# A change to a kernel

A Trainium2 kernel in raw Bass. Each change is traced through the code before it is run; then its result is given, and at the end why.

## The inputs

From the reference program:

~~~python
D_MODEL = 1024
BATCH = 1
SEQ = 256
DEPTH = 2
DEC_BATCH = 8
DEC_SEQ = 1
PAST_LEN = 256
PAGE_SIZE = 128
N_A_LAYERS = DEPTH // 2
N_B_LAYERS = DEPTH - N_A_LAYERS
N_DENSE = (DEPTH + 1) // 2
N_MOE = DEPTH // 2
GLA_HEADS = 4
GLA_KEY_DIM = D_MODEL // 2
GLA_VAL_DIM = D_MODEL
GLA_DK = GLA_KEY_DIM // GLA_HEADS
GLA_DV = GLA_VAL_DIM // GLA_HEADS
GLA_GATE_RANK = 16
GLA_GATE_NORM = 16.0
GLA_CHUNK = 64
GLA_IN_DIM = 2 * GLA_KEY_DIM + 2 * GLA_VAL_DIM + GLA_GATE_RANK
SB_HEADS = 16
SB_HEAD_DIM = D_MODEL // SB_HEADS
SB_QBLOCK = 128
SB_BIAS_INIT = -7.0
D_FF = 2816
N_EXPERTS = 8
TOP_K = 2
D_FF_EXPERT = 3584
EPS = 1e-6
kernel_name = "yoco_gla_stickbreaking_adaln_decoder_step"
~~~

The reference program's inputs, by name, type and shape:

~~~text
x_prompt: float32 [1, 256, 1024]
x_sample: float32 [8, 1, 1024]
cache_k: float32 [20, 128, 16, 64]
cache_v: float32 [20, 128, 16, 64]
state_gla: float32 [1, 8, 4, 128, 256]
page_table: int32 [8, 2]
c_prompt: float32 [1, 1024]
c_sample: float32 [8, 1024]
ada_w: float32 [2, 1024, 6144]
ada_b: float32 [2, 6144]
norm_mix: float32 [2, 1024]
norm_ffn: float32 [2, 1024]
gla_w_in: float32 [1, 1024, 3088]
gla_w_gate2: float32 [1, 16, 512]
gla_b_gate: float32 [1, 512]
gla_norm: float32 [1, 256]
gla_w_out: float32 [1, 1024, 1024]
kv_norm: float32 [1024]
kv_ada_w: float32 [1024, 2048]
kv_ada_b: float32 [2048]
kv_w: float32 [1024, 2048]
sb_w_q: float32 [1, 1024, 1024]
sb_b: float32 [1, 16]
sb_w_out: float32 [1, 1024, 1024]
ffn_w_gate_up: float32 [1, 1024, 5632]
ffn_w_down: float32 [1, 2816, 1024]
moe_w_router: float32 [1, 1024, 8]
moe_b_router: float32 [1, 8]
moe_w_gate_up: float32 [1, 8, 1024, 7168]
moe_w_down: float32 [1, 8, 3584, 1024]
final_norm: float32 [1024]
final_ada_w: float32 [1024, 2048]
final_ada_b: float32 [2048]
~~~

## The kernel

This version passes the check below. Parts that the changes do not touch are left out, as marked.

~~~python
from contextlib import ExitStack
import concourse.bass as bass
from concourse import mybir
ALU = mybir.AluOpType
ACT = mybir.ActivationFunctionType
AX = mybir.AxisListType
F32 = mybir.dt.float32
F32R = mybir.dt.float32r
U32 = mybir.dt.uint32
I32 = mybir.dt.int32
P = 128
D = 1024
KC = D // P
# ... lines 14 to 16 left out
TT = 3
TOK = [P, P, NB]
NC9 = 1 + NB
STRIP = 32
# ... lines 21 to 27 left out
FF, FE, NE = 2816, 3584, 8
# ... lines 29 to 39 left out
CAP = 96
ROUNDS = 3
OUT = D // (ROUNDS + 1)
ROUNDS_AT = (3, 3, 2, 3, 3, 3, 3, 2)
CAP_AT = [STRIP * r for r in ROUNDS_AT]
LIGHT = [p for p in range(len(ROUNDS_AT)) if ROUNDS_AT[p] == 2]
E_RING = 6
TILE = 4096
MIX0, FFN0, MIX1, KV, FFN1, FINAL = range(6)
# ... lines 49 to 52 left out
ROOT_NO = {MIX0: 0, FFN0: 1, MIX1: 2, FFN1: 3, FINAL: 4}
SHIFT = {MIX0: 0, FFN0: 24, KV: 96, MIX1: 48, FFN1: 72, FINAL: 112}
SCALE = {MIX0: 8, FFN0: 32, KV: 104, MIX1: 56, FFN1: 80, FINAL: 120}
GAIN = {MIX0: 0, FFN0: 16, KV: 32, MIX1: 8, FFN1: 24, FINAL: 40}
GATE = {MIX0: 16, FFN0: 40, MIX1: 64, FFN1: 88}
GLA_GAIN, GLA_BIAS, VEC_B = 48, 50, 54
ADA_PARTS = ([(0,), (2,), (1,), (3,), (4,), (5,), (6, 7, 8, 9), (10, 11, 16, 17), (12, 13, 14, 15), (24, 25, 26, 27),
              (18, 19, 20, 21), (22,), (23,), (28, 29, 30, 31)])
PART_BANKS = (0, 1, 0, 1, 2, 3, 2, 4, 5, 4, 6, 7, 6, 2)
PART_OF = [part for part, blocks in enumerate(ADA_PARTS) for _ in blocks]
FIRST_OF = [PART_OF.index(part) for part in PART_OF]
LAST_OF = [FIRST_OF[i] + len(ADA_PARTS[PART_OF[i]]) - 1 for i in range(len(PART_OF))]
BESIDE_STATES = {1: 8, 3: 9}
# ... lines 66 to 70 left out
ADA_NEEDED = {m: parts_before(n) for m, n in {MIX0: 4, FFN0: 10, MIX1: 18, KV: 22, FFN1: 26, FINAL: 32}.items()}
# ... lines 72 to 87 left out
LAST_IN = [max(n for n, s in enumerate(SLOT_AT) if s == slot) for slot in OLD_SLOTS]
# ... lines 89 to 91 left out
DOWN_CHUNKS = (4, 4, 4, 4, 3, 3, 3, 3)
PER_E = UP_TILES + len(DOWN_CHUNKS)
# ... lines 94 to 99 stand in the diff
SAMPLES_AT = 18
WORK = 13 * 1024 + 96
WORK3 = WORK - 3 * P - SH
SPLIT = [t for t in STREAM if t[0] not in ("k_cache", "v_cache", "ada")]
UNIT_AT = {t: 4 * n for n, t in enumerate(SPLIT)}
# ... lines 105 to 123 left out
def build(nc, A, O, cap=CAP):
    y_prompt, y_sample, k_prompt, v_prompt, gla_prompt, k_sample, v_sample, gla_sample = O
    ctx = ExitStack()
    with ctx:
# ... lines 128 to 143 left out
        mod = sb("mod", [P, P, NC9])
        gain = sb("gain", [P, 6, KC, NC9])
# ... lines 146 to 154 left out
        ident = sb("ident", [P, P])
        ones = sb("ones", [P, P])
        neg_after = sb("neg_after", [P, P])
        before = sb("before", [P, P])
# ... lines 159 to 167 left out
        psum = ctx.enter_context(nc.psum_tensor("psum", [P, 8 * 512], F32))
        pb = [psum[:, i * 512:(i + 1) * 512] for i in range(8)]
# ... lines 170 to 265 left out
        size_key = st_sb(stage, "size_key", [P, NE])
# ... lines 267 to 273 left out
        is_at = st_sb(stage, "is_at", [P, NE, NE])
        by_pair = st_sb(stage, "by_pair", [P, NE, NE])
# ... lines 276 to 284 left out
        h_tok = st_sb(stage, "h_tok", [P, TT, D])
# ... lines 286 to 288 left out
        token_r = st_sb(stage, "token_r", [P, TT, 2], F32R)
        row_from = st_sb(stage, "row_from", [P, NE], U32)
        x_tok = st_sb(stage, "x_tok", [P, 2, D])
# ... lines 292 to 294 left out
        picks = st_sb(routing, "picks", [P, NE * TT, CAP], F32R)
# ... lines 296 to 298 left out
        xe = st_sb(gathered, "xe", [P, KC, CAP])
# ... lines 300 to 309 left out
        last_kept = y_g[0:KC, 0:3 * P]
# ... lines 311 to 322 left out
        S = {}
# ... lines 324 to 427 left out
        def rows(w, lo, n, c0=0, c1=D):
            return w[lo:lo + n * P, c0:c1].rearrange("(k p) c -> p k c", p=P)
        @block.sync
        def _(eng):
# ... lines 432 to 493 left out
                    eng.dma_start(cols8(dst), rows(w, 0, KC, c, c + 512)).then_inc(landing, 16)
# ... lines 495 to 502 stand in the diff
                eng.dma_start(to, src).then_inc(e_loaded[j], 16)
# ... lines 504 to 513 left out
        def _(eng):
            eng.memset(ones[:], 1.0).then_inc(S["consts"], 1)
            eng.memset(ident[:], 0.0).then_inc(S["consts"], 1)
# ... lines 517 to 537 left out
            for g in range(STRIPS):
                lo = g * STRIP
                eng.tensor_copy(of_sample[lo:lo + STRIP, :], ident[lo:lo + STRIP, lo + STRIP - NB:lo + STRIP]).then_inc(S["consts"], 1)
# ... lines 541 to 573 left out
            eng.tensor_copy(ident_r[:], ident[:]).then_inc(S["att_consts"], 1)
# ... lines 575 to 577 left out
            for g in range(STRIPS):
                lo, at0 = g * STRIP, g % 2 * 2 + g // 2
                eng.wait_ge(S["att_consts"], 4 + 2 * g)
                eng.tensor_copy(own[lo:lo + STRIP, :],
                                ident[lo:lo + STRIP, lo + g % 2 * 8:lo + g % 2 * 8 + 8]).then_inc(S["att_consts"], 1)
# ... lines 583 to 596 left out
            for t, outs in ((0, (k_prompt, v_prompt)), (1, (k_prompt, v_prompt)), (2, (k_sample, v_sample))):
                for s, o in enumerate(outs):
                    flat = o.rearrange("b s h d -> (b s) (h d)")
                    lo = t * P if t < 2 else 0
                    eng.dma_start(flat[lo:lo + TOK[t], :],
                                  kvtok[0:TOK[t], t, s * D:(s + 1) * D]).then_inc(S["kv_stored"], 16)
            def expert_rows(e):
# ... lines 604 to 615 stand in the diff
                    expert_rows(e)
            with eng.Else():
                for t in range(TT):
                    eng.wait_ge(S["y_kept"], 2 * t + 2)
                    dst_y = (y_prompt[0, t * P:(t + 1) * P, :] if t < 2 else y_sample.rearrange("b s d -> (b s) d"))
                    eng.dma_start(dst_y, ytok[0:TOK[t], t, :]).then_inc(S["y_stored"], 16)
# ... lines 622 to 627 left out
        def _(eng):
# ... lines 629 to 643 left out
            def ada_turn(i):
                if i != LAST_OF[i]:
                    return
                part = PART_OF[i]
                eng.wait_ge(S["ada_copied"], part + 1)
                for j in range(4):
                    last = eng.transpose(part_bank(i)[:, j * P:(j + 1) * P], ada_row[:, part % 2, j * P:(j + 1) * P], ident[:])
                last.then_inc(S["ada_turned"], 1)
# ... lines 652 to 661 left out
            def ada_whole(i):
                landed(eng, "ada", i)
                ada_strips(i, 0)
                ada_strips(i, 1)
            def ada_behind(m):
                eng.wait_ge(S["ada_kept"], parts_before(BEHIND_SUMS[m][0]))
# ... lines 668 to 672 left out
            def ada(lo, hi, ends=False):
                for u in range(lo, hi):
                    i, j = u // 4, u % 4
                    if j == 0 and i >= 1 and i in ADA_STARTS:
                        eng.wait_ge(S["ada_kept"], parts_before(i))
                    elif j == 0 and i >= 2 and i == FIRST_OF[i]:
                        eng.wait_ge(S["ada_kept"], parts_before(i - 1))
# ... lines 680 to 691 left out
            eng.transpose(pb[4][:, P:P + VEC_B], h[0:VEC_B, 1, 0:P], ident[0:VEC_B, 0:VEC_B]).then_inc(S["vec_turned"], 1)
# ... lines 693 to 704 left out
            eng.wait_ge(S["ada_kept"], 1)
# ... lines 706 to 714 left out
            eng.wait_ge(S["ada_kept"], 2)
# ... lines 716 to 719 left out
            def free_bank(n):
                if n >= 4:
                    who, value = empt[n - 4]
                    eng.wait_ge(S[who], value)
# ... lines 724 to 727 left out
            def project(kind, n_tiles, m, first=0, then=None):
                for i in range(first, n_tiles):
                    for js in ((0, 1, 2), (3,)) if i == 0 and m in (IN_FFN, IN_Q) else ((0,), (1,), (2,), (3,)):
# ... lines 731 to 733 left out
                        for k in range(KC):
                            if i == 0 and 0 in js:
                                if k == 0 and m in SHORT_IN:
                                    eng.wait_ge(S["hsl_ready"], SHORT_IN.index(m) + 1)
# ... lines 738 to 874 left out
            eng.wait_ge(S["ada_kept"], parts_before(10))
# ... lines 876 to 882 left out
            for i in range(11):
                if i in BESIDE_UP:
                    eng.wait_ge(S["ada_kept"], parts_before(BESIDE_UP[i]))
# ... lines 886 to 916 left out
            eng.wait_ge(S["ada_kept"], parts_before(22))
# ... lines 918 to 920 left out
            def behind_kv(i):
                if i in TURN_AFTER:
                    if TURN_AFTER[i] == 0:
                        eng.wait_ge(S["ada_kept"], parts_before(22))
# ... lines 925 to 1018 left out
            project("sb_out", 2, IN_SB_OUT)
            sum_squares(FFN1)
            eng.wait_ge(S["kept_dve"], empt[-1][1])
            eng.wait_ge(S["ada_kept"], parts_before(28))
            ada_whole(28)
            ada_whole(29)
            def turn_h(i):
                t, a = i // 2, i % 2
                if i >= 2:
                    eng.wait_ge(S["h_tok_kept"], i - 1)
                for j in range(4):
                    last = eng.transpose(pb[6 + i % 2][0:TOK[t], j * P:(j + 1) * P], h[:, 4 * a + j, t * P:t * P + TOK[t]], ident[:])
                last.then_inc(S["h_tok_turned"], 1)
            eng.wait_ge(S["hs_ready"], FFN1 + 1)
            for k in range(KC):
                eng.wait_ge(S["h_ready"], LONG_NO[FFN1] * KC + k + 1)
                last = eng.matmul(pb[4][0:NE, 0:T], w_router[:, k, :], h[:, k, :], start=k == 0, stop=k == KC - 1)
            last.then_inc(S["logits_done"], 1)
            ada_turn(28)
            ada_turn(29)
            eng.wait_ge(S["lg_kept"], 1)
            for t in range(TT):
                last = eng.transpose(pb[5][0:TOK[t], t * NE:(t + 1) * NE], lg8[:, t * P:t * P + TOK[t]], ident[0:NE, 0:NE])
            last.then_inc(S["lg_turned"], 1)
            for i in range(2 * TT):
                turn_h(i)
            eng.wait_ge(S["gates_ready"], 1)
            for t in range(TT):
                n = TOK[t]
                to = pb[5][0:n, t * NE:(t + 1) * NE]
                eng.matmul(to, before[0:n, 0:n], chosen[0:n, t, :], start=True, stop=t == 0)
                for s in range(t):
                    eng.matmul(to, ones[:, 0:n], chosen[:, s, :], start=False, stop=s == t - 1)
            for t in range(TT):
                n = TOK[t]
                last = eng.matmul(pb[5][:, TT * NE:(TT + 1) * NE], ones[0:n, :], chosen[0:n, t, :], start=t == 0, stop=t == 2)
            last.then_inc(S["count_done"], 1)
            ada_whole(30)
            def find(e, bank):
                for t in range(TT):
                    last = eng.matmul(bank[0:CAP, 2 * e:2 * e + 2], picks[0:TOK[t], e * TT + t, :], token_r[0:TOK[t], t, :],
# ... lines 1060 to 1082 stand in the diff
                            last = eng.transpose(pb[bank0 + a][:, k * CAP:k * CAP + n], xe_rows[0:n, (4 * a + k) * P:(4 * a + k + 1) * P],
                                                 ident[0:n, 0:n])
                        last.then_inc(S["xe_turned"], 1)
                def up_rounds(outs, tokens, j, k, width, first, stop, behind=None):
                    pieces = expert_cols(j, k, 0, 4 * width).rearrange("p (c s i) -> p c s i", c=4, s=4)
                    for r in ((0, 2, 1) if behind else range(len(outs))):
                        if behind and r == 1:
                            eng.wait_ge(S["y_e_kept"], behind)
# ... lines 1091 to 1105 left out
                def light_rounds(outs, tokens, j, k, width, first, stop):
# ... lines 1107 to 1109 left out
                            last = eng.matmul(outs[r][s * STRIP:(s + 1) * STRIP, :], tokens[:, s % 2 * STRIP:(s % 2 + 1) * STRIP], w,
                                              start=first and r == 0, stop=stop, skip_group_check=True)
# ... lines 1112 to 1125 stand in the diff
                    for e in range(NE):
                        for t in range(TT):
                            n = TOK[t]
                            last = eng.matmul(pb[5][0:CAP, e:e + 1], picks[0:n, e * TT + t, :].bitcast(F32), gate_tok[0:n, t, e:e + 1],
                                              start=t == 0, stop=t == TT - 1)
                    last.then_inc(S["weights_found"], 1)
# ... lines 1132 to 1137 stand in the diff
                        last = eng.matmul(pb[TOKEN_BANKS[0][k // 4]][:, k % 4 * P:(k % 4 + 1) * P], ident[0:KC, k:k + 1].to_broadcast([KC, P]),
                                          last_kept[:, n * P:(n + 1) * P], start=True, stop=True)
                    last.then_inc(S["row_spread"], 1)
                def place_tokens(e, p):
                    n = CAP_AT[p]
# ... lines 1143 to 1148 stand in the diff
                            last = eng.matmul(pb[TOKEN_BANKS[t][c]], place[0:n, p % 2, t * P:(t + 1) * P],
                                              y_of[p][0:n, c * 512:(c + 1) * 512], start=p == PLACED_IN[e][0], stop=p == PLACED_IN[e][-1])
# ... lines 1151 to 1159 left out
                def last_samples():
                    n = CAP_AT[-1]
                    eng.wait_ge(S["y_e_kept"], NE + 1)
# ... lines 1163 to 1166 left out
                def last_tokens(t):
                    n = CAP_AT[-1]
                    eng.wait_ge(S["x_final"], 3 + t)
                    eng.wait_ge(S["y_g_kept"], 2)
                    for c in range(2):
# ... lines 1172 to 1181 stand in the diff
                    for j in range(PER_E):
                        if j < UP_TILES:
                            half, s, tile = j // (2 * HALF_TILES), j % (2 * HALF_TILES) // HALF_TILES, j % HALF_TILES
                            if j == 0 and e == LIGHT[0] + 1:
                                eng.wait_ge(S["samples_added"], 1)
                            if tile == 0 and s == 0 and e + half >= 1:
                                eng.wait_ge(S["e_silu"], 2 * e + half)
                            if tile == 0 and s == 1 and e + half >= 1:
                                eng.wait_ge(S["gate_up_kept"], 2 * e + half)
                            if tile == 0 and s == 1 and e + half == 0:
                                eng.wait_ge(S["rows_placed"], 6)
                            expert_landed(eng, e, j)
                            width = HALVES[half][1]
                            outs = [pb[ROUNDS_AT[e] * s + r][:, 0:width] for r in range(ROUNDS_AT[e])]
                            for n in range(2):
                                k = 2 * tile + n
                                last = up_rounds(outs, xe[:, k, :], j, n, width, k == 0, k == KC - 1,
                                                 behind=e if j == 0 and n == 0 and e == LIGHT[0] + 1 else None)
                        else:
# ... lines 1201 to 1203 left out
                            if i == 0 and e >= 1:
                                eng.wait_ge(S["y_e_kept"], e)
# ... lines 1206 to 1208 left out
                            for k in range(DOWN_CHUNKS[i]):
                                c = sum(DOWN_CHUNKS[:i]) + k
                                if e in LIGHT:
                                    last = light_rounds(down_outs(e), at[:, c, :], j, k, OUT, c == 0, c == FEC - 1)
                                else:
                                    last = rounds(down_outs(e), at[:, c, :], j, k, OUT, c == 0, c == FEC - 1, opens=(0, 2))
                        last.then_inc(S["tile_used"], 1)
# ... lines 1216 to 1225 stand in the diff
                            if j == PLACE_AT[p]:
                                place_tokens(e, p)
                        if e in LIGHT and j == SAMPLES_AT:
# ... lines 1229 to 1235 left out
                for k in range(KC):
# ... lines 1237 to 1243 stand in the diff
                    last = eng.transpose(pb[4][0:NE, t * P:t * P + n], logit[0:n, t, :], ident[0:n, 0:n])
# ... lines 1245 to 1292 left out
        def _(eng):
            steps = [0]
            def link(ins):
                steps[0] += 1
                ins.then_inc(S["act_step"], 1)
                eng.wait_ge(S["act_step"], steps[0])
            def split(m, late=False):
# ... lines 1300 to 1307 left out
                if kind == "gla_out" and i == 0 and m % UNITS in S_UNITS:
                    eng.wait_ge(S[f"s0_moved{S0 + 2 * S_UNITS.index(m % UNITS)}"], 32)
                eng.copy(unit(w_hi, kind, m, ks), quarter(slot(kind, i), kind, m % 4, ks)).then_inc(S["hi_ready"], 1)
# ... lines 1311 to 1317 left out
            eng.copy(c_pad[:, :, 0:NC9], pb[5][:, 0:P].rearrange("p (k c) -> p k c", c=16)[:, :, 0:NC9]).then_inc(S["c_kept"], 1)
            def ada_copy(i):
# ... lines 1320 to 1325 left out
                eng.copy(ada_row[:, part % 2, :], part_bank(i)).then_inc(S["ada_copied"], 1)
# ... lines 1327 to 1343 left out
            def high_part(k):
# ... lines 1345 to 1347 left out
                eng.activation(hh[:, k, 0:TP], x_scaled[:, k, 0:TP], ACT.Identity, bias=mod[:, SHIFT[MIX0] + k, 0:1],
                               scale=gain[:, MIX0, k, 0:1]).then_inc(S["hh_ready"], 1)
# ... lines 1350 to 1355 left out
            eng.copy(hh[:, :, TP:T], h[:, :, TP:T]).then_inc(S["hsh_ready"], 1)
# ... lines 1357 to 1362 left out
            def norm(m, splits=True, during=(), after=None):
# ... lines 1364 to 1376 left out
                if m in SHORT:
                    eng.wait_ge(S["hs_ready"], m + 1)
                    eng.copy(hh[:, :, TP:T], h[:, :, TP:T]).then_inc(S["hsh_ready"], 1)
                    for k in range(KC):
                        eng.wait_ge(S["scaled"], m * KC + k + 1)
                        eng.activation(hh[:, k, 0:TP], h[:, k, 0:TP], ACT.Identity,
                                       bias=mod[:, SHIFT[m] + k, 0:1]).then_inc(S["hh_ready"], 1)
# ... lines 1384 to 1388 left out
                for k in range(KC + 1):
                    if k < KC:
                        eng.wait_ge(S["scaled"], m * KC + k + 1)
                        eng.activation(h[:, k, 0:TP], h[:, k, 0:TP], ACT.Identity, bias=mod[:, SHIFT[m] + k, 0:1],
                                       scale=gain[:, m, k, 0:1]).then_inc(S["h_ready"], 1)
                    if splits and k >= 1:
# ... lines 1395 to 1397 left out
                        eng.copy(hh[:, k - 1, :], h[:, k - 1, :]).then_inc(S["hh_ready"], 1)
# ... lines 1399 to 1423 left out
            def keep_v(t):
# ... lines 1425 to 1427 left out
                eng.copy(ktok[:, t, :], pb[6]).then_inc(S["v_kept"], 1)
            for i in range(24):
# ... lines 1430 to 1443 left out
                if i == 22:
                    eng.wait_ge(S["kvs_turned"], 1)
                    eng.copy(rows_kv, pb[7][:, 0:3 * P]).then_inc(S["kvs_kept"], 1)
# ... lines 1447 to 1466 left out
            for b in range(NB):
                if b in BESIDE_STATES:
                    ada(4 * BESIDE_STATES[b], 4 * BESIDE_STATES[b] + 4)
                if b in (4, 6):
                    t = b // 6
                    eng.wait_ge(S["o_gated"], 2 * t + 2)
                    eng.copy(by_half(hh, t), by_half(h, t)).then_inc(S["o_hi"], 1)
# ... lines 1474 to 1482 left out
            eng.copy(hh[:, :, TP:T], h[:, :, TP:T]).then_inc(S["hh_ready"], KC)
# ... lines 1484 to 1489 left out
            for i in range(FFC + 1):
# ... lines 1491 to 1498 left out
                if i >= 1:
                    eng.wait_ge(S["kept_dve"], empt[BLOCK_AT["ffn_up", 2 * i - 2]][1])
                    eng.copy(act_hi[:, i - 1, :], act32[:, (i - 1) % 2, :]).then_inc(S["act_hi_ready"], 1)
# ... lines 1502 to 1509 left out
            eng.copy(qs_tok[:, 512:D], pb[5][0:NB, :]).then_inc(S["qs_kept"], 1)
            def keep_kv(i):
                t, q = TURNS[i]
                eng.wait_ge(S["kv_turned"], i + 1)
                eng.copy(kvtok[0:TOK[t], t, q * 512:(q + 1) * 512], pb[6 + i % 2][0:TOK[t], :]).then_inc(S["kv_kept"], 1)
            for i in range(16):
                eng.copy(kvq[:, i, :], block("kv", i)).then_inc(S["kept_act"], 1)
# ... lines 1517 to 1534 left out
            for g in range(G + 1):
# ... lines 1536 to 1540 left out
                if g >= 1:
                    eng.wait_ge(S["pv_done"], g)
                    eng.copy(hh[:, g - 1, 0:TP], pb[4][:, 0:TP]).then_inc(S["hh_ready"], 1)
# ... lines 1544 to 1555 left out
            eng.copy(hh[:, :, TP:T], rows_s).then_inc(S["os_hi"], 1)
# ... lines 1557 to 1561 left out
            eng.copy(lg8[:], pb[4][0:NE, 0:T]).then_inc(S["lg_kept"], 1)
            def keep_h_tok(i):
                t, a = i // 2, i % 2
                eng.wait_ge(S["h_tok_turned"], i + 1)
                eng.copy(h_tok[0:TOK[t], t, a * 512:(a + 1) * 512], pb[6 + i % 2][0:TOK[t], :]).then_inc(S["h_tok_kept"], 1)
            def send_rows(t):
                eng.wait_ge(S["h_tok_kept"], 2 * t + 2)
                eng.dma_start(h_rows[t * P:t * P + TOK[t], :], h_tok[0:TOK[t], t, :]).then_inc(S["h_rows_sent"], 16)
# ... lines 1570 to 1574 left out
            eng.preload_act_table_set("natural_log_exp_and_others")
# ... lines 1576 to 1596 stand in the diff
                def one_expert(e):
                    n = ROUNDS_AT[e]
# ... lines 1599 to 1606 stand in the diff
                        eng.activation(silu_e[:, 0:n * width].rearrange("p (r c) -> p r c", r=n),
                                       psum[:, 0:n * 512].rearrange("p (r c) -> p r c", r=n)[:, :, 0:width],
                                       ACT.Silu).then_inc(S["e_silu"], 1)
                def keep_last_columns(y):
                    for r in range(ROUNDS):
                        eng.copy(y[r * STRIP:(r + 1) * STRIP, ROUNDS * OUT:D], psum[CAP:P, 6 * 512 + r * OUT:6 * 512 + (r + 1) * OUT])
                def keep_first_columns(y):
                    eng.copy(y[0:CAP, 0:ROUNDS * OUT], psum[0:CAP, 6 * 512:6 * 512 + ROUNDS * OUT]).then_inc(S["y_e_kept"], 1)
                def keep_pieces(y, bank, odd):
# ... lines 1616 to 1625 stand in the diff
                        keep_pieces(y_of[e], Y_BANKS[e], 0).then_inc(S["y_e_kept"], 1)
# ... lines 1627 to 1633 left out
                keep_pieces(y_e, Y_BANKS[-1], 1).then_inc(S["y_e_kept"], 1)
                eng.wait_ge(S["y_g_kept"], 1)
                keep_pieces(y_e, Y_BANKS[-1], 0).then_inc(S["y_e_kept"], 1)
# ... lines 1637 to 1641 left out
                def put_out(t):
                    eng.wait_ge(S["y_final"], t + 1)
                    eng.dma_start(y_prompt[0, t * P:(t + 1) * P, :], x_tok[:, t, :]).then_inc(S["y_stored"], 16)
# ... lines 1645 to 1653 left out
            with eng.Else():
                eng.wait_ge(S["gateT_done"], 1)
                eng.copy(gateT[:], pb[4][0:NE, 0:T]).then_inc(S["gateT_kept"], 1)
                for e in range(NE):
                    eng.wait_ge(S["gbc_done"], e + 1)
                    eng.copy(gate_bc[:, e, :], pb[6 + e % 2][:, 0:T]).then_inc(S["gbc_kept"], 1)
# ... lines 1660 to 1667 left out
                for i in range(6):
                    t, a = i // 2, i % 2
                    eng.wait_ge(S["y_turned"], i + 1)
                    eng.copy(ytok[0:TOK[t], t, a * 512:(a + 1) * 512], pb[4 + i % 2][0:TOK[t], :]).then_inc(S["y_kept"], 1)
        @block.vector
        def _(eng):
            steps = [0]
            def link(ins):
                steps[0] += 1
                ins.then_inc(S["dve_step"], 1)
                eng.wait_ge(S["dve_step"], steps[0])
            def split(m, late=False):
# ... lines 1680 to 1684 left out
                if kind == "gla_out" and i == 0 and m % UNITS in S_UNITS:
                    eng.wait_ge(S[f"s0_moved{S0 + 2 * S_UNITS.index(m % UNITS) + 1}"], 32)
# ... lines 1687 to 1695 left out
            def ada_add(i):
# ... lines 1697 to 1700 left out
                if len(blocks) > 1:
# ... lines 1702 to 1708 left out
                    last.then_inc(S["ada_kept"], 1)
# ... lines 1710 to 1713 left out
                eng.tensor_tensor(to, to, vec_a[:, 4 * o:4 * o + 4].unsqueeze(2).to_broadcast([P, 4, NC9]),
                                  ALU.add).then_inc(S["ada_kept"], 1)
# ... lines 1716 to 1732 left out
            def gain_half(a):
                ks = slice(4 * a, 4 * a + 4)
                eng.wait_ge(S["ada_kept"], 2 * a + 2)
# ... lines 1736 to 1765 left out
            eng.wait_ge(S["hsh_ready"], SHORT.index(MIX0) + 1)
# ... lines 1767 to 1776 left out
            def norm(m):
                eng.wait_ge(S["ada_kept"], ADA_NEEDED[m])
# ... lines 1779 to 1973 left out
            eng.wait_ge(S["ada_kept"], parts_before(14))
# ... lines 1975 to 1994 left out
            eng.wait_ge(S["hsh_ready"], SHORT.index(KV) + 1)
# ... lines 1996 to 2010 left out
            def page1_scores(b):
                eng.tensor_tensor(page_of(b, 1), page_of(b, 1), q_rows[b % Q_ROWS], ALU.mult).then_inc(S["prod1_ready"], 1)
                eng.wait_ge(S["prod1_ready"], b + 1)
                eng.tensor_reduce(zs[:, 1, b, 0:SH], by_head(page_of(b, 1)), AX.X, ALU.add).then_inc(S["z_s_ready"], 1)
# ... lines 2015 to 2032 left out
            def own_values(i):
# ... lines 2034 to 2036 left out
                eng.tensor_tensor(own_v, pb[5].rearrange("p (h d) -> p h d", h=8),
                                  own.unsqueeze(2).to_broadcast([P, 8, SD]), ALU.mult).then_inc(S["own_ready"], 1)
# ... lines 2039 to 2106 left out
            def pick_rows(lo, hi):
                n = (hi - lo) * TT
                return eng.tensor_tensor(picks[:, lo * TT:hi * TT, :], slot_no[:].unsqueeze(1).to_broadcast([P, n, CAP]),
                                         slot_m[:, lo:hi, :].rearrange("p e t -> p (e t)").unsqueeze(2).to_broadcast([P, n, CAP]),
                                         ALU.is_equal)
            pick_rows(0, 1).then_inc(S["rows_placed"], 1)
            sizes = pb[5][:, TT * NE:(TT + 1) * NE]
            ranked = by_pair[:, 1:NE, 1:NE]
            link(eng.scalar_tensor_tensor(size_key[:], sizes, float(NE), iota[:, 0:NE], ALU.mult, ALU.add))
            link(eng.tensor_tensor(ranked, size_key[:, 1:NE].unsqueeze(1).to_broadcast([P, NE - 1, NE - 1]),
                                   size_key[:, 1:NE].unsqueeze(2).to_broadcast([P, NE - 1, NE - 1]), ALU.is_lt))
            link(eng.tensor_reduce(size_rank[:, 1:NE], ranked, AX.X, ALU.add))
            link(eng.tensor_scalar(load_of[:, 1:NE], size_rank[:, 1:NE], float(len(LIGHT)), float(STRIP), ALU.is_lt, ALU.mult))
# ... lines 2120 to 2129 stand in the diff
            link(eng.tensor_tensor(by_pair[:], is_at[:], each, ALU.mult))
            link(eng.tensor_reduce(expert_at[:], by_pair[:], AX.X, ALU.add))
# ... lines 2132 to 2140 left out
            with eng.If(busiest <= cap):
                branched = steps[0]
                eng.wait_ge(S["ada_kept"], ADA_NEEDED[FINAL])
                eng.scalar_tensor_tensor(gain[:, FINAL, :, :], mod[:, SCALE[FINAL]:SCALE[FINAL] + KC, :], 1.0,
# ... lines 2145 to 2164 stand in the diff
                    eng.tensor_tensor(pieces(y_g[0:n, :], 0), pb[Y_BANKS[-1]][0:n, :].rearrange("p (r c) -> p r c", r=2),
                                      pieces(row_bc[0:n, 0, :], 0), ALU.mult).then_inc(S["y_g_kept"], 1)
# ... lines 2167 to 2175 stand in the diff
                    eng.wait_ge(S["weights_found"], 1)
                    link(eng.tensor_tensor(by_pair[0:CAP, :, :], is_at[0:CAP, :, :],
                                           pb[5][0:CAP, 0:NE].unsqueeze(1).to_broadcast([CAP, NE, NE]), ALU.mult))
                    link(eng.tensor_reduce(weight_at[0:CAP, :], by_pair[0:CAP, :, :], AX.X, ALU.add))
# ... lines 2180 to 2189 left out
                def early(e, t):
# ... lines 2191 to 2194 left out
                    eng.tensor_tensor(x_tok[:, t, :], x_tok[:, t, :], sums, ALU.add).then_inc(S["x_final"], 1)
# ... lines 2196 to 2220 left out
                def add_early(e):
                    early(e, 0)
                    early(e, 1)
                    eng.wait_ge(S["back_turned"], 1 + LIGHT.index(e))
# ... lines 2225 to 2242 left out
                def add_last(t):
                    eng.wait_ge(S["back_turned"], 3 + t)
                    two = lambda v: v.rearrange("p (b c) -> p b c", b=2)
                    eng.tensor_tensor(two(x_tok[:, t, :]), bank_pair(t), two(x_tok[:, t, :]), ALU.add).then_inc(S["x_final"], 1)
# ... lines 2247 to 2260 left out
                eng.tensor_reduce(squares_s[:], tmp8[:].rearrange("p k b -> p b k"), AX.X, ALU.add).then_inc(S["ss_s"], 1)
# ... lines 2262 to 2268 left out
                eng.tensor_tensor(hs, hs, mod[:, SHIFT[FINAL]:SHIFT[FINAL] + KC, 1:NC9], ALU.add).then_inc(S["hs_final"], 1)
            with eng.Else():
# ... lines 2271 to 2281 left out
                with eng.Fori(0, NE) as it:
# ... lines 2283 to 2295 left out
                    for n in range(64):
                        eng.wait_ge(S["down_done"], it * 64 + (n + 1))
                        eng.wait_ge(S["down_kept"], it * 64 + (n + 1))
                        add_to_x(pb[n % 4], n % 8, GATE[FFN1], S["down_part"], it * 64 + (n + 1)).then_inc(S["down_kept"], 1)
# ... lines 2300 to 2321 left out
~~~

## The check

Each version is built for the chip and then run in the instruction-level simulator with its race detector on. The run must end, and the outputs must be finite and agree with the reference within bounds. A version can fail by a data race, a semaphore race, a deadlock, NaN or inf, wrong values, a read of memory that it has not written, or a refusal by the build. The simulator fills memory that was never written with NaN and refuses most reads of bytes that still belong to an earlier tile. The race detector takes semaphore waits and drains, with what follows from them, as order. Queue order serves between TensorE's matmuls and transposes, except in the row-tile case below; on another engine it does not order a compute instruction's write after an earlier compute instruction's read, whatever the distance. It also counts as data races, when nothing orders them, two engines on one PSUM bank and 32-partition quadrant, reads included; two matmuls from different row tiles of one tiling mode into one bank and quadrant; and two Pool instructions in which different Q7 cores both read or both write the same 16 partitions, the cores being counted from each operand's start partition. A wait on an engine's compute instruction covers its earlier compute instructions. Most reads of SBUF or PSUM bytes last written under another tensor's name are refused, padding included.

## Change 1, to the kernel above

~~~diff
--- before.py
+++ after.py
@@ -94,6 +94,7 @@
 EARLY_TILE = ("ada", 30)
 ROWS_TURN_AT = 21
 WEIGHTS_AT = 4
+X_AT = (5, 7)
 SPREAD_AT = (6, 8, 10)
 PLACED_IN = {LIGHT[0]: range(LIGHT[0]), LIGHT[1]: range(LIGHT[0], len(ROUNDS_AT) - 1)}
 PLACE_AT = {0: 12, 1: 14, 2: 5, 3: 7, 4: 9, 5: 11, 6: 13}
@@ -495,8 +496,6 @@
             eng.wait_ge(S["kv_stored"], 16 * 6)
             eng.wait_ge(S["unit_used"], NU)
             for j in (0, 1, *range(3, E_RING)):
-                if j == 3:
-                    eng.wait_ge(S["expert_rows"], 16)
                 if j >= E_RING - RING:
                     eng.wait_ge(*read_out(*STREAM[LAST_IN[j - (E_RING - RING)]]))
                 to, src = load(j, 0)
@@ -604,12 +603,10 @@
                 n = CAP_AT[e]
                 eng.indirect_dma_start(xe_rows[0:n, :], None, h_rows,
                                        bass.IndirectOffsetOnAxis(row_from[0:n, e:e + 1], 0)).then_inc(S["expert_rows"], 16)
-            eng.wait_ge(S["h_rows_sent"], 16 * TT)
-            eng.wait_ge(S["rows_placed"], 2)
-            expert_rows(0)
             eng.wait_ge(S["most_ready"], 1)
             busiest = eng.value_load(most[0:1, 0:1], min_val=0, max_val=T)
             with eng.If(busiest <= cap):
+                eng.wait_ge(S["h_rows_sent"], 16 * TT)
                 eng.wait_ge(S["rows_placed"], 5)
                 for e in range(1, NE):
                     eng.wait_ge(S["xe_turned"], 2 * e)
@@ -1060,23 +1057,31 @@
                                       start=t == 0, stop=t == TT - 1)
                 return last
             eng.wait_ge(S["rows_placed"], 1)
-            find(0, pb[4]).then_inc(S["rows_found"], 1)
+            eng.wait_ge(S["h_tok_kept"], 2 * TT)
+            for a in range(2):
+                for k in range(4):
+                    for t in range(TT):
+                        n = TOK[t]
+                        last = eng.matmul(pb[6 + a][:, k * CAP:(k + 1) * CAP], h_tok[0:n, t, (4 * a + k) * P:(4 * a + k + 1) * P],
+                                          picks[0:n, t, :].bitcast(F32), start=t == 0, stop=t == TT - 1)
+                last.then_inc(S["xe_turned"], 1)
             ada_whole(31)
             ada_turn(30)
-            for lo, hi, value in ((1, 4, 3), (4, NE, 4)):
+            for lo, hi, value in ((0, 4, 3), (4, NE, 4)):
                 eng.wait_ge(S["rows_placed"], value)
                 for e in range(lo, hi):
                     last = find(e, pb[3])
-            last.then_inc(S["rows_found"], 1)
+            last.then_inc(S["rows_found"], 2)
             ada_turn(31)
             eng.wait_ge(S["most_ready"], 1)
             busiest = eng.value_load(most[0:1, 0:1], min_val=0, max_val=T)
             with eng.If(busiest <= cap):
-                eng.wait_ge(S["last_gains"], 1)
-                for n, row in enumerate((mod[:, GATE[FFN1]:GATE[FFN1] + KC, 0], gain[:, FINAL, :, 0],
-                                         mod[:, SHIFT[FINAL]:SHIFT[FINAL] + KC, 0])):
-                    last = eng.transpose(pb[2][0:KC, n * P:(n + 1) * P], row, ident[:])
-                last.then_inc(S["once_turned"], 1)
+                def turn_last():
+                    eng.wait_ge(S["last_gains"], 1)
+                    for n, row in enumerate((mod[:, GATE[FFN1]:GATE[FFN1] + KC, 0], gain[:, FINAL, :, 0],
+                                             mod[:, SHIFT[FINAL]:SHIFT[FINAL] + KC, 0])):
+                        last = eng.transpose(pb[4][0:KC, n * P:(n + 1) * P], row, ident[:])
+                    last.then_inc(S["once_turned"], 1)
                 def turn_rows(bank0, n):
                     for a in range(2):
                         for k in range(4):
@@ -1112,14 +1117,12 @@
                     return last
                 def down_outs(e):
                     return [psum[:, Y_BANKS[e] * 512 + r * OUT:Y_BANKS[e] * 512 + (r + 1) * OUT] for r in range(ROUNDS_AT[e])]
-                def turn_x():
-                    for i in range(4):
-                        t, a = i // 2, i % 2
-                        bank = (0, 1, 4, 5)[i]
-                        if bank == 4:
-                            eng.wait_ge(S["rows_placed"], 2)
+                def turn_x(t):
+                    eng.wait_ge(S["y_e_kept"], LIGHT[0])
+                    eng.wait_ge(S["once_kept"], 1 + 2 * t)
+                    for a in range(2):
                         for j in range(4):
-                            last = eng.transpose(pb[bank][:, j * P:(j + 1) * P], x[:, 4 * a + j, t * P:(t + 1) * P], ident[:])
+                            last = eng.transpose(pb[6 + a][:, j * P:(j + 1) * P], x[:, 4 * a + j, t * P:(t + 1) * P], ident[:])
                         last.then_inc(S["once_turned"], 1)
                 def find_weights():
                     eng.wait_ge(S["gates_kept"], 1)
@@ -1132,6 +1135,7 @@
                 def spread_row(n):
                     if n == 0:
                         eng.wait_ge(S["weights_kept"], 1)
+                        eng.wait_ge(S["once_kept"], 1)
                     else:
                         eng.wait_ge(S["row_kept"], n)
                     for k in range(KC):
@@ -1143,6 +1147,7 @@
                     if p == PLACED_IN[e][0]:
                         eng.wait_ge(S["y_e_kept"], e)
                         eng.wait_ge(S["row_kept"], 3)
+                        eng.wait_ge(S["once_kept"], 5)
                     eng.wait_ge(S["place_ready"], p + 1)
                     for t in range(2):
                         for c in range(2):
@@ -1172,10 +1177,6 @@
                         last = eng.matmul(pb[TOKEN_BANKS[t][c]], place[0:n, (NE - 1) % 2, t * P:(t + 1) * P],
                                           y_g[0:n, c * 512:(c + 1) * 512], start=True, stop=True)
                     last.then_inc(S["back_turned"], 1)
-                turn_x()
-                eng.wait_ge(S["expert_rows"], 16)
-                turn_rows(6, CAP_AT[0])
-                eng.wait_ge(S["once_kept"], 5)
                 for e in range(NE):
                     eng.wait_ge(S["xe_act_kept"], e + 1)
                     eng.wait_ge(S["xe_dve_kept"], e + 1)
@@ -1216,10 +1217,13 @@
                         if j == ROWS_TURN_AT and e == LIGHT[0]:
                             eng.wait_ge(S["x_final"], 2)
                         if j == ROWS_TURN_AT and e + 1 < NE:
-                            eng.wait_ge(S["expert_rows"], 16 * (e + 2))
+                            eng.wait_ge(S["expert_rows"], 16 * (e + 1))
                             turn_rows(3, CAP_AT[e + 1])
                         if e == LIGHT[0] and j == WEIGHTS_AT:
+                            turn_last()
                             find_weights()
+                        if e == LIGHT[0] and j in X_AT:
+                            turn_x(X_AT.index(j))
                         if e == LIGHT[0] and j in SPREAD_AT:
                             spread_row(SPREAD_AT.index(j))
                         for p in PLACED_IN.get(e, ()):
@@ -1237,7 +1241,6 @@
                     last = eng.transpose(pb[5 + k // 4][0:NB, k % 4 * P:(k % 4 + 1) * P], h[:, k, TP:T], ident[:])
                 last.then_inc(S["hs_turned"], 1)
             with eng.Else():
-                eng.wait_ge(S["expert_rows"], 16)
                 eng.wait_ge(S["down_kept"], 1)
                 for t in range(TT):
                     n = TOK[t]
@@ -1576,21 +1579,19 @@
             ada_copy(30)
             eng.wait_ge(S["gates_exp"], 1)
             eng.activation(e2[:, 0:TT], e2[:, 0:TT], ACT.Exp).then_inc(S["gates_exp_done"], 1)
+            def keep_rows(e, bank=3):
+                n = CAP_AT[e]
+                eng.wait_ge(S["xe_turned"], 2 * e + 1)
+                eng.copy(xe[:, 0:4, 0:n], pb[bank][:, 0:4 * CAP].rearrange("p (k c) -> p k c", k=4)[:, :, 0:n]).then_inc(S["xe_act_kept"], 1)
+            keep_rows(0, 6)
             ada_copy(31)
             eng.preload_act_table_set("silu_and_others")
             eng.wait_ge(S["most_ready"], 1)
             busiest = eng.value_load(most[0:1, 0:1], min_val=0, max_val=T)
             with eng.If(busiest <= cap):
-                def keep_rows(e, bank=3):
-                    n = CAP_AT[e]
-                    eng.wait_ge(S["xe_turned"], 2 * e + 1)
-                    eng.copy(xe[:, 0:4, 0:n], pb[bank][:, 0:4 * CAP].rearrange("p (k c) -> p k c", k=4)[:, :, 0:n]).then_inc(S["xe_act_kept"], 1)
-                eng.wait_ge(S["once_turned"], 1)
-                eng.copy(last_kept, pb[2][0:KC, 0:3 * P]).then_inc(S["once_kept"], 1)
-                for i in range(4):
+                def keep_x(i):
                     eng.wait_ge(S["once_turned"], i + 2)
-                    eng.copy(x_tok[:, i // 2, i % 2 * 512:(i % 2 + 1) * 512], pb[(0, 1, 4, 5)[i]]).then_inc(S["once_kept"], 1)
-                keep_rows(0, 6)
+                    eng.copy(x_tok[:, i // 2, i % 2 * 512:(i % 2 + 1) * 512], pb[6 + i % 2]).then_inc(S["once_kept"], 1)
                 def keep_row(n):
                     eng.wait_ge(S["row_spread"], n + 1)
                     eng.copy(row_bc[:, n, :].rearrange("p (b c) -> p b c", b=2), bank_pair(0)).then_inc(S["row_kept"], 1)
@@ -1599,8 +1600,15 @@
                     for half in range(2):
                         width = HALVES[half][1]
                         if e == LIGHT[0] and half == 1:
-                            for row in range(3):
-                                keep_row(row)
+                            eng.wait_ge(S["once_turned"], 1)
+                            eng.copy(last_kept, pb[4][0:KC, 0:3 * P]).then_inc(S["once_kept"], 1)
+                            keep_x(0)
+                            keep_x(1)
+                            keep_row(0)
+                            keep_x(2)
+                            keep_x(3)
+                            keep_row(1)
+                            keep_row(2)
                         eng.wait_ge(S["tile_used"], e * PER_E + (half * 2 + 1) * HALF_TILES)
                         if half == 1:
                             eng.wait_ge(S["gate_up_kept"], e * 2 + 1)
@@ -1616,10 +1624,11 @@
                     n = 2 * STRIP
                     return eng.copy(y[0:n, :].rearrange("p (r s c) -> p r s c", r=2, s=2)[:, :, odd, :],
                                     pb[bank][odd * n:odd * n + n, :].rearrange("p (r c) -> p r c", r=2))
-                eng.wait_ge(S["h_rows_sent"], 16 * TT)
                 for e in range(NE - 1):
                     one_expert(e)
                     keep_rows(e + 1)
+                    if e == LIGHT[0]:
+                        eng.wait_ge(S["h_rows_sent"], 16 * TT)
                     eng.wait_ge(S["tile_used"], e * PER_E + PER_E)
                     if e in LIGHT:
                         keep_pieces(y_of[e], Y_BANKS[e], 1)
@@ -2120,10 +2129,14 @@
             link(eng.tensor_tensor(load_of[:], load_of[:], sizes, ALU.add))
             link(eng.tensor_reduce(w1[:, 7:8], load_of[:], AX.X, ALU.max))
             eng.tensor_copy(most[:], w1[:, 7:8]).then_inc(S["most_ready"], 1)
-            eng.wait_ge(S["rows_found"], 1)
-            eng.tensor_copy(row_from[0:CAP, 0:1], pb[4][0:CAP, 0:1]).then_inc(S["rows_placed"], 1)
-            pick_rows(1, 4).then_inc(S["rows_placed"], 1)
+            pick_rows(1, 4).then_inc(S["rows_placed"], 2)
             pick_rows(4, NE).then_inc(S["rows_placed"], 1)
+            def keep_rows(e, bank=4):
+                n = CAP_AT[e]
+                eng.wait_ge(S["xe_turned"], 2 * e + 2)
+                eng.tensor_copy(xe[:, 4:KC, 0:n],
+                                pb[bank][:, 0:4 * CAP].rearrange("p (k c) -> p k c", k=4)[:, :, 0:n]).then_inc(S["xe_dve_kept"], 1)
+            keep_rows(0, 7)
             each = iota[:, 0:NE].unsqueeze(1).to_broadcast([P, NE, NE])
             link(eng.tensor_tensor(is_at[:], rank_at[:].unsqueeze(2).to_broadcast([P, NE, NE]),
                                    size_rank[:].unsqueeze(1).to_broadcast([P, NE, NE]), ALU.is_equal))
@@ -2145,20 +2158,14 @@
                                          vec_b[:, GAIN[FINAL]:GAIN[FINAL] + KC].unsqueeze(2).to_broadcast([P, KC, NC9]),
                                          ALU.add, ALU.mult).then_inc(S["last_gains"], 1)
                 eng.wait_ge(S["rows_found"], 2)
-                found = pb[3][0:CAP, 2:2 * NE].rearrange("p (e n) -> p e n", n=2)[:, :, 0]
-                by_place = by_pair[0:CAP, 1:NE, 1:NE]
-                link(eng.tensor_tensor(by_place, is_at[0:CAP, 1:NE, 1:NE], found.unsqueeze(1).to_broadcast([CAP, NE - 1, NE - 1]),
-                                       ALU.mult))
-                link(eng.tensor_reduce(size_key[0:CAP, 1:NE], by_place, AX.X, ALU.add))
-                eng.tensor_copy(row_from[0:CAP, 1:NE], size_key[0:CAP, 1:NE]).then_inc(S["rows_placed"], 2)
+                found = pb[3][0:CAP, 0:2 * NE].rearrange("p (e n) -> p e n", n=2)[:, :, 0]
+                by_place = by_pair[0:CAP, :, :]
+                link(eng.tensor_tensor(by_place, is_at[0:CAP, :, :], found.unsqueeze(1).to_broadcast([CAP, NE, NE]), ALU.mult))
+                link(eng.tensor_reduce(size_key[0:CAP, :], by_place, AX.X, ALU.add))
+                eng.tensor_copy(row_from[0:CAP, :], size_key[0:CAP, :]).then_inc(S["rows_placed"], 2)
                 eng.tensor_tensor(gate_tok[:], hit[:], per_expert(w1[:, 0:TT]), ALU.mult)
                 link(eng.tensor_tensor(by_second[:], hit2[:], per_expert(w2[:, 0:TT]), ALU.mult))
                 eng.tensor_tensor(gate_tok[:], gate_tok[:], by_second[:], ALU.add).then_inc(S["gates_kept"], 1)
-                def keep_rows(e, bank=4):
-                    n = CAP_AT[e]
-                    eng.wait_ge(S["xe_turned"], 2 * e + 2)
-                    eng.tensor_copy(xe[:, 4:KC, 0:n],
-                                    pb[bank][:, 0:4 * CAP].rearrange("p (k c) -> p k c", k=4)[:, :, 0:n]).then_inc(S["xe_dve_kept"], 1)
                 def gate_rows():
                     n = 2 * STRIP
                     pieces = lambda v, odd: v.rearrange("p (r s c) -> p r s c", r=2, s=2)[:, :, odd, :]
@@ -2167,9 +2174,8 @@
                     eng.wait_ge(S["y_e_kept"], NE)
                     eng.tensor_tensor(pieces(y_g[0:n, :], 1), pieces(y_e[0:n, :], 1), pieces(row_bc[0:n, 0, :], 1),
                                       ALU.mult).then_inc(S["y_g_kept"], 1)
-                keep_rows(0, 7)
-                eng.wait_ge(S["h_rows_sent"], 16 * TT)
                 def keep_weights():
+                    eng.wait_ge(S["h_rows_sent"], 16 * TT)
                     link(eng.tensor_copy(row_no[0:CAP, 0, :], row_from[0:CAP, :]))
                     for t in (1, 2):
                         eng.tensor_scalar(row_no[0:CAP, t, :], row_no[0:CAP, 0, :], float(-t * P), None, ALU.add)
~~~

### Trace

1. Hunks, in order.
- `X_AT = (5, 7)` is a new constant.
- Sync: slot 3 of the expert ring drops its wait on `expert_rows` 16.
- GpSimd: `expert_rows(0)` and its two waits go. `h_rows_sent` 48 is now waited inside the If.
- TensorE before the branch: `find(0, pb[4])` is replaced by 24 matmuls of `h_tok` with `picks` into pb[6] and pb[7], `xe_turned` +1 each. `find` covers experts 0 to 7 in pb[3], `rows_found` +2.
- TensorE in the branch: the transposes of gate, gain and shift become `turn_last()`, moved from pb[2] to pb[4] and to e=2, j=4. `turn_x(t)` moves to pb[6] and pb[7] at e=2, j=5 and 7. `spread_row(0)` and `place_tokens` gain `once_kept` waits. The block `turn_x()`, `expert_rows` 16, `turn_rows(6, ...)`, `once_kept` 5 before the expert loop goes. `expert_rows` counts drop by 16.
- ScalarE: `keep_rows(0, 6)` moves before `ada_copy(31)`. The `last_kept` and `x_tok` copies move to expert 2. The `h_rows_sent` wait moves to e=2.
- VectorE: `row_from` column 0 joins the others, and `keep_rows(0, 7)` moves right after `pick_rows(4, NE)`. `h_rows_sent` moves into `keep_weights`.

2. New matmuls: are the operands legal and written? The stationary operand is `h_tok[0:n, t, 128 columns]`, fp32, and the moving one is `picks[0:n, t, :].bitcast(F32)`, n = 128, 128, 8. Both start at partition 0. The output is [128, 96] at columns 0, 96, 192, 288 of one bank, 384 of 512. Each k runs start at t=0 and stop at t=2 before the next k opens, so a later start that clears the bank's written-bits hurts no open group. `h_tok_kept` 6 covers the copies out of pb[6] and pb[7] by `keep_h_tok` as well as the rows of `h_tok`. `rows_placed` 1 covers `picks` of expert 0. Closed.

3. Counts of `rows_placed`: `pick_rows(0, 1)` gives 1, `pick_rows(1, 4)` gives 3, `pick_rows(4, NE)` gives 4, the `row_from` copy gives 6. TensorE waits 1, 3, 4, 6 and GpSimd waits 5. All can be met. `rows_found` reaches 2 in one step, and VectorE waits 2. `xe_turned` is 1 and 2 for expert 0, then 3 and 4 from `turn_rows(3, ...)` at e=0, j=21, matching `2 * e + 1` and `2 * e + 2`. `expert_rows` is now 16 after expert 1, and e=0 waits 16. At e=6 it waits 112, which is 7 gathers. Closed.

4. Does the early `keep_rows` make a cycle? ScalarE's `keep_rows(0, 6)` waits `xe_turned` 1, which needs `rows_placed` 1 and `h_tok_kept` 6, both earlier than it on their engines. TensorE's `ada_turn(31)` waits for `ada_copied` from `ada_copy(31)`, after `keep_rows`, but the matmuls stand before it on TensorE. VectorE's `keep_rows(0, 7)` waits `xe_turned` 2, raised before TensorE asks for `rows_placed` 3. No cycle.

5. `row_from`: `found` is now [96, 8] of pb[3], columns 0 to 15 written by `find(0..7)`. `by_place` is [96, 8, 8], each step is linked, and `size_key` is wide enough. Whether `is_at` is right for place 0 depends on a setup left out, but `weight_at` already uses the whole of `is_at`. Closed as far as printed.

6. `h_tok` lifetime after the moved `h_rows_sent` waits: GpSimd waits 48 before the first gather, `expert_rows` 16 lets TensorE turn rows, and `xe_turned` 3 lets ScalarE's `keep_rows(1)` pass. So `y_of[0]`, written after `keep_rows(1)`, follows the sends. `silu_e` of expert 0 precedes that, and its placement is left out, so nothing is concluded there.

7. Banks at the first expert. The removed block held two waits that guarded banks: `last_gains` 1 before writing pb[2], and `once_kept` 5 before the expert loop. What was in pb[2]? `PART_BANKS[13]` is 2, and part 13 is positions 28 to 31. `ada_turn(31)` is the one that acts, because LAST_OF[28..31] = 31. It issues four transposes into `part_bank(i)`, columns 0 to 511, then `last.then_inc(S["ada_turned"], 1)`. The definition of `part_bank` is left out, but its table names bank 2. VectorE's `ada_add` must then read the turned block and raise `ada_kept`.

8. When can that VectorE read happen? `ada_turn(31)` follows, on TensorE, the wait `rows_placed` 4, raised by `pick_rows(4, NE)`. The very next VectorE instruction after that is `keep_rows(0, 7)`, with no line left out between. So the read of part 13 lies after `keep_rows(0, 7)` in VectorE's queue, and before the wait `ada_kept` ADA_NEEDED[FINAL] in the If completes. An `ada_add` placed before `pick_rows(4, NE)` would block itself.

9. Which waits does TensorE meet between `ada_turn(31)` and its next write of pb[2]? First `most_ready` 1, raised before `pick_rows(1, 4)`. Then, at e=0, `xe_act_kept` 1 and `xe_dve_kept` 1. The latter is raised by `keep_rows(0, 7)` itself, earlier than the `ada_add`. At j=0: e=0 is not LIGHT[0]+1, `e + half >= 1` is false, and the wait `rows_placed` 6 applies only for s == 1. Then `expert_landed`, about a weight load. `outs` is `pb[3 * 0 + r]` for r = 0, 1, 2, so round 2 writes pb[2] with a start at k=0.

10. Could another wait carry the order? `rows_placed` 6 follows VectorE's `ada_kept` wait and would cover it, but it guards s=1, after the four tiles of s=0 have written pb[2]. `last_gains` is now waited only in `turn_last()` at e=2. `e_loaded` of tile 0 comes from the sync queue, whose printed waits are on stores and on units or stream tiles being used, none on `ada_kept`. The body of `up_rounds` in lines 1091 to 1105 is left out; it is untouched, and the version before had no need of such a wait there, since `last_gains` served.

11. So the VectorE read of pb[2] (part 13) and TensorE's first expert 0 matmul into pb[2] are unordered. The Trainium skill's PSUM page states that a TensorE write and a VectorE access of one bank and quadrant must be kept apart, with no arbitration. The new matmul may also overwrite the block before it is added, spoiling the last modulation values.

12. The remaining moves at e=2. `turn_x(0)` waits `y_e_kept` 2, so pb[6] and pb[7] of expert 1 are out, and `once_kept` 1. `turn_x(1)` waits `once_kept` 3, after both copies of t=0. ScalarE's order `last_kept`, x0, x1, row 0, x2, x3, rows 1 and 2 matches j = 4, 5, 6, 7, 8, 10 on TensorE. Expert 2 has two rounds, so its up banks are 0 to 3 and pb[4] is free once `xe_dve_kept` 3 has passed. `place_tokens` waits `once_kept` 5 before `x_tok` is added to. No fault found.

13. Weighing: counts, operands and the later moves hold. The dropped `last_gains` and `once_kept` waits leave pb[2] unguarded at expert 0's first tile, on every schedule as far as recorded order goes. A race detector working from waits should report it before any value is compared. Forecast: a data race on PSUM bank 2 between VectorE's last `ada_add` and TensorE's first expert matmul. The residual doubt is a wait in the unprinted lines.

Verdict before the run: it fails with a data race (chance of passing: 17 in 100).

### Result

The version failed with a data race.

~~~text
PsumBankConflict: PSUM bank conflict (core 0): DVE READ(psum) and the earlier PE WRITE(psum) both use PSUM bank 2, partitions 0-31, and nothing orders them: the earlier instruction is PE instruction #4088 and engine DVE is only synchronized with PE instructions through #4079.
Prior Instruction I-6514 :  PE Matmult out=[dt.float32@psum_set+1024:[[4096, 32], [1, 512]]] in=[dt.float32@e_ring0_set:[[4096, 128], [512, 4], [1, 128]], dt.float32@xe_set+64:[[768, 128], [1, 32]]] start_tensor_calc=True stop_tensor_calc=False tile_size=(128, 32) tile_position=(0, 0) 
Current Instruction I-15840 : DVE TensorTensor wait:S[ada_turned]>=14 out=[dt.float32@mod_set+1008:[[1152, 128], [1, 144]]] in=[dt.float32@psum_set+1024:[[4096, 128], [32, 4], [128, 4], [1, 9]], dt.float32@vec_a_set+112:[[128, 128], [1, 16], [0, 9]]] op=AluOpType.add  update:S[ada_kept]++1
~~~

## Trying a fix

Steps 7 to 11 found this fault: bank 2, the DVE read waiting `ada_turned` 14, and PE #4088, the expert's start matmul, with DVE covered only through #4079. TensorE needs the `ada_kept` count that includes this add, before the expert loop; waiting for `last_gains` would delay it further.

~~~diff
--- before.py
+++ after.py
@@ -1178,4 +1178,5 @@
                                           y_g[0:n, c * 512:(c + 1) * 512], start=True, stop=True)
                     last.then_inc(S["back_turned"], 1)
+                eng.wait_ge(S["ada_kept"], ADA_NEEDED[FINAL])
                 for e in range(NE):
                     eng.wait_ge(S["xe_act_kept"], e + 1)
~~~

The wait uses the count that VectorE itself requires before `last_gains`, so it covers the last add's read of bank 2. That add needs only `ada_turned` 14, raised earlier on TensorE, so no cycle is expected. What remains is a second fault hidden by the first: `silu_e`, VectorE's expert 0 products or the later `x_tok` copies could overlap memory still in use, since those placements are left out. A pass is more likely than not. Chance of passing: 75 in 100.

The patched version passed the check.

The run confirms that ordering TensorE behind `ada_kept` removes the race and brings no deadlock; the patched version was not run on a chip. The body of `parts_before`, which gives the count in `ADA_NEEDED[FINAL]`, is left out, so that the count includes the last add rests on the run. The wait cures the fault and leaves the change whole. Rounds 0 and 1 of expert 0's first tile, which do not touch the shared bank, now wait too. The forecast's "needs only `ada_turned` 14" omits queue order: by step 8, `keep_rows(0, 7)` and its `xe_turned` 2 come first, also raised earlier.

## Why change 1 failed

The deciding rule is in the check, the message and the Trainium skill's PSUM page: a TensorE write and a VectorE read on one bank and quadrant must be ordered.

Before the change, `last_gains` 1, raised after VectorE's own `ada_kept` wait, stood on TensorE ahead of the expert loop and ordered the read.

That page measures error 1004 and wrong data on a collision, and the matmul could also overwrite the block unread. A chip would be exposed to harm.

The trace in hindsight. The forecast was right, by the real cause. Steps 7 to 10 decided it.

Step 7 is false in "The removed block held two waits that guarded banks: `last_gains` 1": step 1's removed block holds one such wait, `once_kept` 5. `last_gains` 1 came from a separate hunk and was moved into `turn_last()`, so step 13's "dropped `last_gains`" should read moved to e=2, j=4.

Steps 7 and 10 rested on left-out lines, the body of `part_bank` and the rest of `up_rounds`. The message settles both. The points left open in steps 5 and 6 raised no fault in the patched version's run, though their lines stay unprinted.

To carry over. When a change moves or drops a wait, list the PSUM banks that the wait also guarded, and check for each bank and quadrant that the last access by another engine is still ordered before the next access there.
